# Sliding-window attention scores: key and query layout over 128 partitions, paired row-tile matmuls, and the score banks

A Trainium2 kernel in raw Bass, reviewed for correctness before it was run.

## The reference

~~~python
import math
import jax, jax.numpy as jnp
from jax import lax
import numpy as np
D_MODEL = 1024
BATCH = 1
SEQ = 512
DEPTH = 2
CHUNK = 64
N_MIXERS = 2
N_SSD_LAYERS = (DEPTH + 1) // 2
N_SWA_LAYERS = DEPTH // 2
EPS = 1e-6
D_FF = 4 * D_MODEL
SSD_HEAD_DIM = 64
SSD_INNER = (3 * D_MODEL) // 2
SSD_HEADS = SSD_INNER // SSD_HEAD_DIM
SSD_GROUPS = 4
SSD_STATE = 128
SSD_CONV = 4
SSD_GN = SSD_GROUPS * SSD_STATE
SSD_CONV_DIM = SSD_INNER + 2 * SSD_GN
SSD_IN = SSD_INNER + SSD_CONV_DIM + SSD_HEADS
SWA_HEAD_DIM = 64
SWA_Q_HEADS = D_MODEL // SWA_HEAD_DIM
SWA_KV_HEADS = 4
SWA_WINDOW = 128
SWA_WINDOW_CHUNKS = SWA_WINDOW // CHUNK
SWA_Q_WIDTH = SWA_Q_HEADS * SWA_HEAD_DIM
SWA_KV_WIDTH = SWA_KV_HEADS * SWA_HEAD_DIM
SWA_IN = SWA_Q_WIDTH + 2 * SWA_KV_WIDTH
MEM_TOKENS = 256
MEM_HEADS = 4
MEM_HEAD_DIM = 128
MEM_WIDTH = MEM_HEADS * MEM_HEAD_DIM
REL_BUCKETS = 32
REL_MAX_DIST = 128
kernel_name = "hybrid_ssd_swa_sink_memxattn_trunk"
def rmsnorm(x, g):
    xf = x.astype(jnp.float32)
    y = xf * lax.rsqrt(jnp.mean(xf * xf, axis=-1, keepdims=True) + EPS)
    return (y * g.astype(jnp.float32)).astype(x.dtype)
def causal_depthwise_conv(x, w, b):
    k = w.shape[0]
    c = x.shape[-1]
    y = lax.conv_general_dilated(x, w[:, None, :].astype(x.dtype), window_strides=(1,),
                                 padding=[(k - 1, 0)],
                                 dimension_numbers=("NWC", "WIO", "NWC"),
                                 feature_group_count=c)
    return y + b.astype(x.dtype)
def ssd_chunked_scan(xh, dt, A, Bm, Cm):
    b, s = xh.shape[:2]
    nc = s // CHUNK
    r = SSD_HEADS // SSD_GROUPS
    f32 = jnp.float32
    X = (xh.astype(f32) * dt[..., None]).reshape(b, nc, CHUNK, SSD_GROUPS, r, SSD_HEAD_DIM)
    dA = (dt * A).reshape(b, nc, CHUNK, SSD_GROUPS, r)
    Bc = Bm.astype(f32).reshape(b, nc, CHUNK, SSD_GROUPS, SSD_STATE)
    Cc = Cm.astype(f32).reshape(b, nc, CHUNK, SSD_GROUPS, SSD_STATE)
    cs = jnp.cumsum(dA, axis=2)
    causal = jnp.tril(jnp.ones((CHUNK, CHUNK), dtype=bool))[None, None, :, :, None, None]
    seg = cs[:, :, :, None] - cs[:, :, None, :]
    Lmat = jnp.exp(jnp.where(causal, seg, -jnp.inf))
    CB = jnp.einsum("bclgn,bcsgn->bclsg", Cc, Bc)
    y_diag = jnp.einsum("bclsgr,bcsgrp->bclgrp", CB[..., None] * Lmat, X)
    decay_states = jnp.exp(cs[:, :, -1:] - cs)
    states = jnp.einsum("bclgn,bclgrp->bcgrpn", Bc, X * decay_states[..., None])
    chunk_decay = jnp.exp(cs[:, :, -1])
    def step(h, inp):
        dec, st = inp
        return dec[..., None, None] * h + st, h
    h0 = jnp.zeros((b, SSD_GROUPS, r, SSD_HEAD_DIM, SSD_STATE), f32)
    _, prev = lax.scan(step, h0, (jnp.moveaxis(chunk_decay, 1, 0), jnp.moveaxis(states, 1, 0)))
    prev = jnp.moveaxis(prev, 0, 1)
    y_off = jnp.einsum("bclgn,bcgrpn->bclgrp", Cc, prev) * jnp.exp(cs)[..., None]
    return (y_diag + y_off).reshape(b, s, SSD_HEADS, SSD_HEAD_DIM)
def ssd_mixer(zxbcdt, conv_w, conv_b, dt_bias, A_log, D_skip, gate_norm):
    b, s = zxbcdt.shape[:2]
    z = zxbcdt[..., :SSD_INNER]
    xBC = zxbcdt[..., SSD_INNER:SSD_INNER + SSD_CONV_DIM]
    dt_raw = zxbcdt[..., SSD_INNER + SSD_CONV_DIM:]
    xBC = jax.nn.silu(causal_depthwise_conv(xBC, conv_w, conv_b))
    xh = xBC[..., :SSD_INNER].reshape(b, s, SSD_HEADS, SSD_HEAD_DIM)
    Bm = xBC[..., SSD_INNER:SSD_INNER + SSD_GN].reshape(b, s, SSD_GROUPS, SSD_STATE)
    Cm = xBC[..., SSD_INNER + SSD_GN:].reshape(b, s, SSD_GROUPS, SSD_STATE)
    dt = jax.nn.softplus((dt_raw + dt_bias).astype(jnp.float32))
    A = -jnp.exp(A_log.astype(jnp.float32))
    y = ssd_chunked_scan(xh, dt, A, Bm, Cm)
    y = y + D_skip.astype(jnp.float32)[:, None] * xh.astype(jnp.float32)
    y = y.reshape(b, s, SSD_INNER) * jax.nn.silu(z.astype(jnp.float32))
    yg = y.reshape(b, s, SSD_GROUPS, SSD_INNER // SSD_GROUPS)
    yg = yg * lax.rsqrt(jnp.mean(yg * yg, axis=-1, keepdims=True) + EPS)
    y = yg.reshape(b, s, SSD_INNER) * gate_norm.astype(jnp.float32)
    return y.astype(zxbcdt.dtype)
def t5_bucket(rel):
    nb = REL_BUCKETS // 2
    max_exact = nb // 2
    base = jnp.where(rel > 0, nb, 0)
    n = jnp.abs(rel)
    large = max_exact + (jnp.log(jnp.maximum(n, 1).astype(jnp.float32) / max_exact)
                         / math.log(REL_MAX_DIST / max_exact) * (nb - max_exact)).astype(jnp.int32)
    large = jnp.minimum(large, nb - 1)
    return base + jnp.where(n < max_exact, n, large)
def swa_sink_attention(q, k, v, sinks, rel_bias):
    b, s = q.shape[:2]
    nc = s // CHUNK
    g = SWA_Q_HEADS // SWA_KV_HEADS
    band = SWA_WINDOW_CHUNKS * CHUNK
    pad = band - CHUNK
    qb = q.reshape(b, nc, CHUNK, SWA_KV_HEADS, g, SWA_HEAD_DIM)
    kp = jnp.pad(k, ((0, 0), (pad, 0), (0, 0), (0, 0)))
    vp = jnp.pad(v, ((0, 0), (pad, 0), (0, 0), (0, 0)))
    kb = jnp.concatenate([kp[:, w * CHUNK:w * CHUNK + s].reshape(b, nc, CHUNK, SWA_KV_HEADS, SWA_HEAD_DIM)
                          for w in range(SWA_WINDOW_CHUNKS)], axis=2)
    vb = jnp.concatenate([vp[:, w * CHUNK:w * CHUNK + s].reshape(b, nc, CHUNK, SWA_KV_HEADS, SWA_HEAD_DIM)
                          for w in range(SWA_WINDOW_CHUNKS)], axis=2)
    scores = jnp.einsum("bcqkgd,bcjkd->bkgcqj", qb, kb,
                        preferred_element_type=jnp.float32) * (SWA_HEAD_DIM ** -0.5)
    qi = jnp.arange(CHUNK)[:, None]
    kj = jnp.arange(band)[None, :]
    bucket = t5_bucket((kj - pad) - qi)
    bias = jnp.transpose(rel_bias.astype(jnp.float32)[bucket], (2, 0, 1))
    scores = scores + bias.reshape(SWA_KV_HEADS, g, CHUNK, band)[None, :, :, None]
    key_pos = jnp.arange(nc)[:, None] * CHUNK - pad + jnp.arange(band)[None, :]
    valid = (key_pos >= 0)[None, None, None, :, None, :]
    scores = jnp.where(valid, scores, -jnp.inf)
    sink = sinks.astype(jnp.float32).reshape(1, SWA_KV_HEADS, g, 1, 1, 1)
    m = jnp.maximum(jnp.max(scores, axis=-1, keepdims=True), sink)
    p = jnp.exp(scores - m)
    denom = jnp.sum(p, axis=-1, keepdims=True) + jnp.exp(sink - m)
    p = (p / denom).astype(v.dtype)
    out = jnp.einsum("bkgcqj,bcjkd->bcqkgd", p, vb)
    return out.reshape(b, s, SWA_Q_WIDTH)
def memory_cross_attention(q_flat, mem_kv):
    b, s = q_flat.shape[:2]
    q = q_flat.reshape(b, s, MEM_HEADS, MEM_HEAD_DIM)
    mk = mem_kv[..., :MEM_WIDTH].reshape(b, -1, MEM_HEADS, MEM_HEAD_DIM)
    mv = mem_kv[..., MEM_WIDTH:].reshape(b, -1, MEM_HEADS, MEM_HEAD_DIM)
    sc = jnp.einsum("bshd,bmhd->bhsm", q, mk, preferred_element_type=jnp.float32) * (MEM_HEAD_DIM ** -0.5)
    p = jax.nn.softmax(sc, axis=-1).astype(mv.dtype)
    return jnp.einsum("bhsm,bmhd->bshd", p, mv).reshape(b, s, MEM_WIDTH)
def squared_relu_mlp(u, w_up, w_down):
    return jnp.square(jax.nn.relu(u @ w_up)) @ w_down
def setup_inputs(seed: int = 0) -> dict:
    key = jax.random.key(seed)
    ks = jax.random.split(key, 32)
    f32 = jnp.float32
    def nrm(k, shape, scale):
        return jax.random.normal(k, shape, f32) * scale
    def gain(k, shape):
        return 1.0 + 0.02 * jax.random.normal(k, shape, f32)
    dt0 = jnp.exp(jax.random.uniform(ks[5], (N_SSD_LAYERS, SSD_HEADS), f32,
                                     math.log(1e-3), math.log(1e-1)))
    return {
        "x": nrm(ks[0], (BATCH, SEQ, D_MODEL), 1.0),
        "mem": nrm(ks[1], (BATCH, MEM_TOKENS, D_MODEL), 1.0),
        "ssd_w_in": nrm(ks[2], (N_SSD_LAYERS, D_MODEL, SSD_IN + MEM_WIDTH), D_MODEL ** -0.5),
        "ssd_conv_w": nrm(ks[3], (N_SSD_LAYERS, SSD_CONV, SSD_CONV_DIM), SSD_CONV ** -0.5),
        "ssd_conv_b": nrm(ks[4], (N_SSD_LAYERS, SSD_CONV_DIM), 0.02),
        "ssd_dt_bias": dt0 + jnp.log(-jnp.expm1(-dt0)),
        "ssd_A_log": jnp.log(jax.random.uniform(ks[6], (N_SSD_LAYERS, SSD_HEADS), f32, 1.0, 16.0)),
        "ssd_D": gain(ks[7], (N_SSD_LAYERS, SSD_HEADS)),
        "ssd_gate_norm": gain(ks[8], (N_SSD_LAYERS, SSD_INNER)),
        "ssd_w_out": nrm(ks[9], (N_SSD_LAYERS, SSD_INNER + MEM_WIDTH, D_MODEL), (SSD_INNER + MEM_WIDTH) ** -0.5),
        "swa_w_in": nrm(ks[10], (N_SWA_LAYERS, D_MODEL, SWA_IN + MEM_WIDTH), D_MODEL ** -0.5),
        "swa_sinks": nrm(ks[11], (N_SWA_LAYERS, SWA_Q_HEADS), 0.5),
        "swa_w_out": nrm(ks[12], (N_SWA_LAYERS, SWA_Q_WIDTH + MEM_WIDTH, D_MODEL), (SWA_Q_WIDTH + MEM_WIDTH) ** -0.5),
        "rel_bias": nrm(ks[13], (REL_BUCKETS, SWA_Q_HEADS), 0.5),
        "mem_norm": gain(ks[14], (DEPTH, D_MODEL)),
        "w_mem_kv": nrm(ks[15], (DEPTH, D_MODEL, 2 * MEM_WIDTH), D_MODEL ** -0.5),
        "norm_mix_pre": gain(ks[16], (DEPTH, D_MODEL)),
        "norm_mix_post": gain(ks[17], (DEPTH, D_MODEL)),
        "norm_mlp_pre": gain(ks[18], (DEPTH, D_MODEL)),
        "norm_mlp_post": gain(ks[19], (DEPTH, D_MODEL)),
        "w_up": nrm(ks[20], (DEPTH, D_MODEL, D_FF), D_MODEL ** -0.5),
        "w_down": nrm(ks[21], (DEPTH, D_FF, D_MODEL), D_FF ** -0.5),
    }
def reference(x, mem, ssd_w_in, ssd_conv_w, ssd_conv_b, ssd_dt_bias, ssd_A_log, ssd_D,
              ssd_gate_norm, ssd_w_out, swa_w_in, swa_sinks, swa_w_out, rel_bias,
              mem_norm, w_mem_kv, norm_mix_pre, norm_mix_post, norm_mlp_pre, norm_mlp_post,
              w_up, w_down):
    b, s = x.shape[:2]
    h = x
    for i in range(DEPTH):
        j = i // N_MIXERS
        mem_kv = rmsnorm(mem, mem_norm[i]) @ w_mem_kv[i]
        u = rmsnorm(h, norm_mix_pre[i])
        if i % N_MIXERS == 0:
            proj = u @ ssd_w_in[j]
            y_mix = ssd_mixer(proj[..., :SSD_IN], ssd_conv_w[j], ssd_conv_b[j], ssd_dt_bias[j],
                              ssd_A_log[j], ssd_D[j], ssd_gate_norm[j])
            y_mem = memory_cross_attention(proj[..., SSD_IN:], mem_kv)
            w_out = ssd_w_out[j]
        else:
            proj = u @ swa_w_in[j]
            q = proj[..., :SWA_Q_WIDTH].reshape(b, s, SWA_Q_HEADS, SWA_HEAD_DIM)
            k = proj[..., SWA_Q_WIDTH:SWA_Q_WIDTH + SWA_KV_WIDTH].reshape(b, s, SWA_KV_HEADS, SWA_HEAD_DIM)
            v = proj[..., SWA_Q_WIDTH + SWA_KV_WIDTH:SWA_IN].reshape(b, s, SWA_KV_HEADS, SWA_HEAD_DIM)
            y_mix = swa_sink_attention(q, k, v, swa_sinks[j], rel_bias)
            y_mem = memory_cross_attention(proj[..., SWA_IN:], mem_kv)
            w_out = swa_w_out[j]
        mixed = jnp.concatenate([y_mix, y_mem], axis=-1) @ w_out
        h = h + rmsnorm(mixed, norm_mix_post[i])
        f = squared_relu_mlp(rmsnorm(h, norm_mlp_pre[i]), w_up[i], w_down[i])
        h = h + rmsnorm(f, norm_mlp_post[i])
    return h
_drawn_inputs = setup_inputs
def setup_inputs(seed=0):
    import zlib
    import numpy as np
    out = dict(_drawn_inputs(seed))
    spreads = {}
    factors = {'ssd_D': 30.753,
     'ssd_gate_norm': 3.814,
     'swa_sinks': 26.293,
     'mem_norm': 8.0,
     'norm_mix_post': 3.111,
     'norm_mlp_pre': 3.383,
     'norm_mlp_post': 3.557,
     'rel_bias': 8.0}
    for name, (base, spread) in spreads.items():
        noise = np.random.default_rng([zlib.crc32(name.encode()), seed]).standard_normal(out[name].shape)
        drawn = base * np.exp(spread * noise) if base else spread * noise
        out[name] = __import__('jax').numpy.asarray(drawn.astype(out[name].dtype))
    for name, factor in factors.items():
        out[name] = (out[name] * factor).astype(out[name].dtype)
    return out
~~~

## The kernel before

This version passed the check below.

Parts that the change does not touch are left out, as marked.

~~~python
import math
from contextlib import ExitStack
import numpy as np
import concourse.bass as bass
from concourse import mybir
F32 = mybir.dt.float32
F32R = mybir.dt.float32r
ALU = mybir.AluOpType
ACT = mybir.ActivationFunctionType
AX = mybir.AxisListType
P = 128
T, D, FF, M = 512, 1024, 4096, 256
KT, NT, MT = D // P, T // P, M // P
EPS = 1e-6
HD, SH, SG, SR = 64, 24, 4, 6
SI = SH * HD
XBC = SI + 2 * SG * P
TAPS = 4
C_DT, C_QM0 = SI + XBC, SI + XBC + SH
QH, KVH, CH = 16, 4, 64
NCH = T // CH
MH = 4
NBUCKET, REL = 32, 192
LOOK = 3
WARM = 20
B_GRP = (0, 3, 5, 7)
B_C = 1
B_Z = (2, 4, 6)
G_Z = 3
B_Q0, N_Q0 = 8, 8
B_MEM, N_MEM = 9, 9
B_W0, N_W0 = 13, 13
B_F0, N_F0 = 17, 15
B_KV, N_KV = 33, 27
B_QA, N_QA = 34, 28
B_QB, N_QB = 35, 29
# ... lines 37 to 39 left out
N_PANELS = 4 * (B_F1 + 16)
ARENA = 211968
U_AT = 93
POOL = 83456
R_RAW, R_ABS, R_E, R_1E, R_LN, R_E1, R_T, R_Q, R_DT, R_DA, R_CS, R_AFT, R_TOT, R_A = range(14)
R_SUM, R_AFTDT = R_E, R_1E
U_MEM = [8, 16]
U0 = [None, 0, 24, 32, 40]
UNITS = NT * SG
UNIT_START = (10, 12, 14, 17, 20, 22, 25, 28, 30, 33, 36, 38, 41, 44, 46, 49)
UNIT_AT = {p: v for v, p in enumerate(UNIT_START)}
CONV_IN = {1: 0, 2: 1, 4: 2, 6: 3, 8: 4}
MEM_AT = {29 + 11 * i + r: (i, r) for i in range(2) for r in range(4)}
Y0_SLOT = {(44 + f, 0): f for f in range(9)} | {(53, 2): 9, (54, 0): 10, (54, 1): 11}
MA_STEP = {(53, 1): 0, (54, 0): 1, (54, 3): 2, (55, 2): 3, (56, 1): 4, (57, 0): 5, (57, 2): 6, (58, 0): 7}
# ... lines 55 to 66 left out
W_FIRST = {1: 0, 2: 1}
W_TURN = {6 + 2 * u: u for u in range(2 * NCH)}
W_LAST = 38
Q_OUT = {14: 0, 16: 1}
QM_OUT = {30: 0, 32: 1}
M_FIRST = (38, 39)
M_TURN = {41 + n: n for n in range(2 * MH)}
M_LAST = 50
# ... lines 75 to 81 left out
def build(nc, a, out):
    ctx = ExitStack()
    with ctx:
        def sem(name):
            return ctx.enter_context(nc.semaphore(name))
        base = (nc.sbuf_base + 31) // 32 * 32
        ctx.enter_context(nc.sbuf_tensor("arena", [P, ARENA // 4], F32))
# ... lines 89 to 151 left out
        csT = put("csT", [NT * SH, P], F32, 91.5)
        csrow = [put(f"csrow{i}", [P, SR, P], F32, 63 + 3 * i) for i in range(3)]
        xtok = [put(f"xtok{i}", [P, 512], F32, 72 + 2 * i) for i in range(2)]
        Kseg = put("Kseg", [P, SR, P], F32, 76)
        DI = put("DI", [P, SR, P], F32, 79)
        CBm = put("CBm", [P, P], F32, 82)
        Xdec = [put(f"Xdec{i}", [P, SR, HD], F32, 82.5 + 1.5 * i) for i in range(2)]
        yoff = put("yoff", [P, SR * HD], F32, 85.5)
        yacc = put("yacc", [P, SR * HD], F32, 87)
        ysq = put("ysq", [P, SR * HD], F32, 88.5)
        state = put("state", [P, SR, HD], F32, 90)
        mp0 = [put(f"mp0{i}", [P, 2, M], F32, U_AT + 24 + 2 * i) for i in range(2)]
        mpT0 = [put(f"mpT0{i}", [P, MT, T], F32, U_AT + 4 * i) for i in range(2)]
        ymhi0 = put("ymhi0", [P, MH, T], F32R, 72)
        ymlo0 = put("ymlo0", [P, MH, T], F32R, 80)
        Y0_AT = (56, 40, 44, 32, 36, 48, 52, 24, 28, 60, 64, 68)
        y0hi = [put(f"y0hi{f}", [P, T], F32R, at0) for f, at0 in enumerate(Y0_AT)]
        y0lo = [put(f"y0lo{f}", [P, T], F32R, at0 + 2) for f, at0 in enumerate(Y0_AT)]
        o0 = put("o0", [P, NT, 512], F32, 0)
        g_post = put("g_post", [P, D], F32, 8)
        g_pre = put("g_pre", [P, D], F32, 12)
        sq = [put(f"sq{i}", [P, T], F32, 16 + 2 * i) for i in range(2)]
        junk = put("junk", [P, D], F32, 16)
        og = [put(f"og{i}", [P, 512], F32, 20 + 2 * i) for i in range(2)]
        u_tok = put("u_tok", [P, D], F32, 88)
        hidhi = put("hidhi", [P, 4, 4, T], F32R, 24)
        hidlo = put("hidlo", [P, 4, 4, T], F32R, 56)
        kT = put("kT", [CH, KVH, T], F32, 0)
        V = put("V", [P, NT, KVH * CH], F32, 8)
        V2 = put("V2", [P, NT, KVH * CH], F32, 12)
        qmT1 = put("qmT1", [P, MH, T], F32, 16)
        y1hi = put("y1hi", [P, 8, T], F32R, 24)
        y1lo = put("y1lo", [P, 8, T], F32R, 40)
        qT = put("qT", [CH, QH // 2, NCH, 2, CH], F32, 56)
        mp1 = [put(f"mp1{i}", [P, 2, M], F32, 108 + 2 * i) for i in range(2)]
        ymhi1 = put("ymhi1", [P, MH, T], F32R, 56)
        ymlo1 = put("ymlo1", [P, MH, T], F32R, 64)
        pT = [nc.alloc_sbuf_tensor_at(f"pT{i}", [P, 4, 2, CH], F32, offset=kv_at + 8192 + 2048 * i)
              for i in range(2)]
        mpT1 = [put(f"mpT1{i}", [P, MT, T], F32, 116 + 4 * i) for i in range(2)]
        bias = nc.alloc_sbuf_tensor_at("bias", [P, 8, P], F32, offset=kv_at)
        satt = nc.alloc_sbuf_tensor_at("satt", [P, 6, 64], F32, offset=small_at)
        sc = [nc.alloc_sbuf_tensor_at("sc0", [P, 4, P], F32, offset=small_at + 2048),
              put("sc1", [P, 4, P], F32, 90)]
        g_mem, g_mix_pre = ([par[:, 16 * j + 8 * i:16 * j + 8 * i + 8] for i in range(2)] for j in range(2))
        g_gate = par[:, 32:44]
        conv_w = par[:, 92:172].rearrange("p (w c) -> p w c", w=TAPS)
        conv_b = par[:, 172:192]
        def channels(o):
            return [16, 17, 18, 19] if o == 1 else [3 * max(o - 1, 0) + x for x in range(3)] + [12 + max(o - 1, 0)]
        G = [ctx.enter_context(nc.psum_tensor(f"G{i}", [P, 512], F32)) for i in range(4)]
        X = [ctx.enter_context(nc.psum_tensor(f"X{i}", [P, 512], F32)) for i in range(4)]
        BM = [X[0], X[2], X[1], X[3]]
        U_BANK = [(G[0], G[1]), (G[2], G[3]), (G[0], G[1]), (X[2], X[3])]
        N_F = (N_F0, N_F1)
        N_OUT = (N_W0, N_F0 + 10, N_W1, N_F1 + 10)
        F_DOWN = (F_W0, F_F0 + 9, F_W1, F_F1 + 9)
        E_OUT = (4 * B_W0 + 8, 4 * B_F0 + 56, 4 * B_W1 + 6, 4 * B_F1 + 56)
        E_NORM = (4 * B_W0 + 16, 4 * B_F0 + 64, 4 * B_W1 + 12, 4 * B_F1 + 64)
        raw_in = [sem(f"raw_in{i}") for i in range(2)]
        raw_b_in = [sem(f"raw_b_in{i}") for i in range(2)]
# ... lines 213 to 259 left out
        skew = nc.dram_tensor("bias_rows", (QH, CH * REL), F32, kind="Internal").ap()
        cs_rows = nc.dram_tensor("cs_rows", (UNITS, SR * P), F32, kind="Internal").ap()
# ... lines 262 to 268 left out
        def _(sp):
            def load(src, blk, q):
                if not (isinstance(blk, int) and 4 * blk + q < 2):
                    sp.wait_ge(lo_done, 4 * blk + q - 1)
                sp.dma_start(raw[q % 2][:, :, :], src).then_inc(raw_in[q % 2], 16)
            def view(w, c0, groups):
                return w[:, c0:c0 + 512 * groups].rearrange("(q k p) (j n) -> q j p k n", k=2, p=P, n=512)
# ... lines 276 to 361 left out
            for n in range(12):
                load(v[n % 6, n // 6], B_W1 + n // 4, n % 4)
                if n == 7:
                    sp.wait_ge(a_o, 2 * NCH)
                    gains("norm_mix_post", "norm_mlp_pre", 1, 1)
            mlp(1, B_F1)
# ... lines 368 to 425 left out
        def _(act):
# ... lines 427 to 438 left out
            def ahead(blk, qs=range(4)):
                for q in qs:
                    hi(blk + (q + LOOK) // 4, (q + LOOK) % 4)
            def token_rms(t, src, junk):
                act.activation(junk, src, ACT.Square, accum_out=tok_rms[:, 0, t:t + 1]).then_inc(tok_sq, 1)
                act.wait_ge(tok_sq, t + 1)
                act.activation(tok_rms[:, 1, t:t + 1], tok_rms[:, 0, t:t + 1], ACT.Sqrt, bias=eps[:, 0:1],
# ... lines 446 to 490 left out
            def memory_exp(i, mp, B, n):
# ... lines 492 to 494 left out
                for t in range(2):
                    j = 2 * n + t
                    act.activation(mp[n % 2][:, t, :], B[n % 2][:, M * t:M * t + M], ACT.Exp,
                                   bias=msum[:, 1, j:j + 1], accum_out=msum[:, 2, j:j + 1]).then_inc(ma_exp, 1)
            def memory_step(i, mp, mpT, yh, B, n, next_panel):
                h, tp = divmod(n, 2)
# ... lines 501 to 520 left out
            def conv_out(o, n):
                for b, ch in enumerate(channels(o)):
# ... lines 523 to 526 left out
                    act.activation(conv[b][:, :], G[b][:, :], ACT.Identity, scale=conv_w[:, TAPS - 1, ch:ch + 1],
                                   bias=conv_b[:, ch:ch + 1]).then_inc(bank_free[b], 1)
            def conv_tanh(o, b0):
                if b0 == 2:
# ... lines 531 to 564 left out
            def first_steps(blk, q):
# ... lines 566 to 593 left out
                elif (blk, q) == (2, 0):
                    act.wait_ge(rel_mm, 1)
                    act.activation(rel_t[:, :], X[3][0:QH, 256:256 + REL], ACT.Copy).then_inc(rel_sb, 1)
                elif (blk, q) == (4, 2):
                    act.wait_ge(rel_sb, 1)
                    act.dma_start(skew.rearrange("h (q r) -> h q r", r=REL),
                                  rel_t[:, :].unsqueeze(1).to_broadcast([QH, CH, REL])).then_inc(rel_out, 16)
                    act.dma_start(sink_row[:, :], a["swa_sinks"].to_broadcast([P, QH])).then_inc(sink_in, 16)
            def panel(p, next_panel=None):
                v = UNIT_AT.get(p - 3)
# ... lines 604 to 629 left out
            for blk in range(B_W0):
# ... lines 631 to 642 left out
                elif blk == B_Q0:
                    act.wait_ge(xbc_done, 20)
                    for b in range(4):
                        group_ready(act, N_Q0, 4 * B_Q0 + 4, b)
                        act.activation(qmT0[:, b, :], G[b][:, :], ACT.Copy,
                                       scale=float(P) ** -0.5).then_inc(bank_free[b], 1)
            def mixer_out_panel(q):
                todo = (B_W0 + q // 4, (q % 4,))
# ... lines 651 to 669 left out
            def bias_rows():
# ... lines 671 to 673 left out
                for s in range(2):
                    act.dma_start(bias[CH * s:CH * s + CH, :, :], rowsv[s][:, :, 0:P]).then_inc(bias_in, 16)
            def first_squares(m, src):
                for t in range(NT):
                    if m % 2 == 0:
# ... lines 679 to 794 left out
                act.wait_ge(panel_done, 4 * B_KV + 4)
                act.activation(V[:, 2 + t, :], X[1][:, 256 * t:256 * t + 256], ACT.Copy).then_inc(half_v, 1)
            for b in (2, 3):
                act.wait_ge(bank_free[b], F_KV + 1)
            act.wait_ge(half_v, 2)
            act.dma_start(V2[0:CH, 1:NT, :], V[CH:P, 0:NT - 1, :]).then_inc(v2_done, 16)
            act.dma_start(V2[CH:P, 1:NT, :], V[0:CH, 1:NT, :]).then_inc(v2_done, 16)
            def w_exp(u):
                w = P if u % NCH else CH
                act.wait_ge(a_neg, u + 1)
                act.activation(satt[:, 2, 4 * u:4 * u + 4], satt[:, 4, 4 * u:4 * u + 4], ACT.Exp).then_inc(a_exp, 1)
                for r in range(4):
                    act.activation(sc[u % 2][:, r, 0:w], sc[u % 2][:, r, 0:w], ACT.Exp,
                                   bias=satt[:, 1, 4 * u + r:4 * u + r + 1],
                                   accum_out=satt[:, 3, 4 * u + r:4 * u + r + 1]).then_inc(a_exp, 1)
            def w_out(u):
                hf, c = divmod(u, NCH)
                act.wait_ge(a_o, u + 1)
                act.activation(y1hi[:, 4 * hf:4 * hf + 4, CH * c:CH * c + CH],
                               X[3][:, 0:256].rearrange("p (r q) -> p r q", r=4), ACT.Copy).then_inc(a_hi, 1)
            def w_turned(u):
                w = P if u % NCH else CH
                act.wait_ge(a_tr, u + 1)
                act.activation(pT[u % 2][0:w, :, :, :],
                               X[2][0:w, :].rearrange("p (r s q) -> p r s q", r=4, s=2), ACT.Copy).then_inc(a_pT, 1)
            def queries(n, blk, j, b):
                group_ready(act, n, 4 * blk + 4, b)
                for s in range(2):
                    half = slice(CH * s, CH * s + CH)
                    cp = act.activation(qT[:, 4 * j + b, :, s, :],
                                        G[b][half, :].rearrange("p (c q) -> p c q", q=CH), ACT.Copy)
                cp.then_inc(bank_free[b], 1)
            def memory_queries(b):
                group_ready(act, N_Q1, 4 * B_Q1 + 4, b)
                act.activation(qmT1[:, b, :], G[b][:, :], ACT.Copy,
                               scale=float(P) ** -0.5).then_inc(bank_free[b], 1)
            def attention_panel(blk, q):
                todo = (blk, (q,))
                first = 4 * (4 * blk + q - SLOT0)
                if first == 0:
                    ahead(*todo)
                    todo = None
                for slot in range(first, first + 4):
                    if W_FIRST.get(slot) == 0:
                        w_exp(0)
                    u = W_TURN.get(slot)
                    if u is not None:
                        if u + 1 < 2 * NCH:
                            w_exp(u + 1)
                        if todo is not None:
                            ahead(*todo)
                            todo = None
                        if u >= 1:
                            w_out(u - 1)
                        w_turned(u)
                    if slot == W_LAST:
                        w_out(2 * NCH - 1)
# ... lines 852 to 877 left out
        def _(dve):
# ... lines 879 to 889 left out
            def ahead(blk, qs=range(4)):
                for q in qs:
                    lo(blk + (q + LOOK) // 4, (q + LOOK) % 4)
            def token_norm(t, src, dst):
                dve.wait_ge(tok_root, t + 1)
                link(dve.reciprocal(tok_rms[:, 2, t:t + 1], tok_rms[:, 1, t:t + 1]))
                dve.tensor_scalar(dst, src, tok_rms[:, 2, t:t + 1], None, ALU.mult).then_inc(tok_norm, 1)
            def u0_lo(k):
                dve.wait_ge(uhi_ready, k + 1)
# ... lines 899 to 980 left out
            def z_out(j):
                n = B_Z[j]
                for b in range(4):
                    dve.wait_ge(z_tanh, 4 * j + b + 1)
                    dve.scalar_tensor_tensor(out=sz[:, b, j, :], in0=tanh[b % 2][:, :], scalar=1.0,
                                             in1=G[b][:, :], op0=ALU.add, op1=ALU.mult).then_inc(bank_free[b], 1)
            def convolve_pair(o, b0, n):
                for b in (b0, b0 + 1):
                    dve.wait_ge(bank_free[b], n + 1)
                for x, w in enumerate((2, 1, 0)):
                    for b in (b0, b0 + 1):
# ... lines 992 to 995 left out
                        dve.scalar_tensor_tensor(out=c, in0=xconv[o][:, b, 0:T - (TAPS - 1 - w)],
                                                 scalar=conv_w[:, w, ch:ch + 1], in1=c, op0=ALU.mult,
                                                 op1=ALU.add).then_inc(conv_ready if w == 0 else conv_step, 1)
            def silu_pair(o, b0):
                for b in (b0, b0 + 1):
                    dve.wait_ge(x_tanh, 4 * o + b + 1)
                    dve.scalar_tensor_tensor(out=xconv[o][:, b, :], in0=tanh[b % 2][:, :], scalar=1.0,
                                             in1=conv[b][:, :], op0=ALU.add, op1=ALU.mult).then_inc(xbc_done, 1)
            def unit_masked(v):
                if v >= 1:
# ... lines 1006 to 1023 left out
            def unit_state(v):
# ... lines 1025 to 1033 left out
                else:
                    dve.wait_ge(s_decayed, decs(v))
                    dve.tensor_tensor(state[:, :, :], new, state[:, :, :], ALU.add).then_inc(s_state, 1)
            def unit_gate(v):
                g, c = divmod(v, NT)
# ... lines 1039 to 1127 left out
            def first_bias(m):
                dve.wait_ge(ss0_done, 4 * m + 4)
                dve.tensor_scalar(stat[:, 1, 4 * m:4 * m + 4], stat[:, 0, 4 * m:4 * m + 4], 1.0 / D, EPS,
                                  ALU.mult, ALU.add).then_inc(bias0_done, 1)
            def gained(m, t):
                c = 4 * m + t
# ... lines 1134 to 1137 left out
            def add_out(m, t):
# ... lines 1139 to 1147 left out
                dve.scalar_tensor_tensor(out=h[:, t, 0:512], in0=o0[:, t, :], scalar=stat[:, 4, c:c + 1],
                                         in1=h[:, t, 0:512], op0=ALU.mult, op1=ALU.add).then_inc(h_half, 1)
                dve.wait_ge(og1_done, c + 1)
                dve.scalar_tensor_tensor(out=h[:, t, 512:1024], in0=og[t % 2][:, :], scalar=stat[:, 4, c:c + 1],
                                         in1=h[:, t, 512:1024], op0=ALU.mult, op1=ALU.add).then_inc(h_done, 1)
            def scaled(m, t):
                c = 4 * m + t
# ... lines 1155 to 1202 left out
            def mlp(i, f0, blk):
                def half_relu(b, src):
                    return dve.tensor_scalar(og[b % 2][:, 0:256], src, 0.0, None, ALU.max)
                def half_hid_lo(x, b):
# ... lines 1207 to 1240 left out
                    hid_lo(3)
                m = 2 * i + 1
                for f in range(2):
                    with dve.Fori(1 - f, 4) as j:
                        up(f, j)
                    n, b0 = N_F[i] + 6 * f + 4, blk + 8 * f + 4
                    ahead(b0)
                    ahead(b0 + 1)
                    if f == 0:
                        ahead(b0 + 2)
                        ahead(b0 + 3)
                    else:
                        for t in range(NT):
                            group_ready(dve, n, 4 * b0 + 8, t)
                            dve.wait_ge(bank_free[t], f0 + 5)
                            dve.tensor_tensor(o0[:, t, :], G[t][:, :], o0[:, t, :], ALU.add).then_inc(bank_free[t], 1)
                        dve.wait_ge(g_post_in, 16 * (m + 1))
                        for t in range(NT):
                            dve.wait_ge(ss0_done, 4 * m + t + 1)
                            dve.tensor_tensor(o0[:, t, :], o0[:, t, :], g_post[:, 0:512], ALU.mult).then_inc(og_done, 1)
                        first_bias(m)
                        ahead(b0 + 2)
                        ahead(b0 + 3, (0,))
            out_proj(B_W0, 8, 0, B_F0)
            mlp(0, F_F0, B_F0)
            boundary(1, B_KV)
            def keys(x, b, src, sem_):
                for s in range(2):
                    half = slice(CH * s, CH * s + CH)
                    tt = dve.tensor_copy(kT[:, 2 * b + s, 256 * x:256 * x + 256], src[half, 256 * b:256 * b + 256])
                tt.then_inc(sem_, 1)
            for b in range(2):
                dve.wait_ge(half_ready, 4 + 2)
                keys(0, b, G[2], bank_free[b])
            ahead(B_KV, (1, 2, 3))
            for b in range(2):
                dve.wait_ge(out_ready, 3 * N_KV + 2)
                keys(1, b, X[0], half_k)
            def queries(n, blk, j, b):
                group_ready(dve, n, 4 * blk + 4, b)
                for s in range(2):
                    half = slice(CH * s, CH * s + CH)
                    tt = dve.tensor_copy(qT[:, 4 * j + b, :, s, :],
                                         G[b][half, :].rearrange("p (c q) -> p c q", q=CH))
                tt.then_inc(bank_free[b], 1)
            ahead(B_QA)
            for b in (0, 2):
                queries(N_QA, B_QA, 0, b)
            dve.wait_ge(sink_in, 16)
            for s in range(2):
                half = slice(CH * s, CH * s + CH)
                link(dve.tensor_copy(sinkb[half, 0, :], sink_row[half, :].rearrange("p (r s) -> p r s", s=2)[:, :, s]))
            link(dve.tensor_scalar(sinkb[:, 1, :], sinkb[:, 0, :], -1.0, None, ALU.mult))
            dve.wait_ge(bias_in, 32)
            def w_scores(u):
                hf, c = divmod(u, NCH)
                w = P if c > 0 else CH
                cols, heads = slice(4 * u, 4 * u + 4), slice(4 * hf, 4 * hf + 4)
                dve.wait_ge(a_s, u + 1)
                if u >= 2:
                    dve.wait_ge(a_tr, u - 1)
                s = X[u % 2][:, :].rearrange("p (r n) -> p r n", r=4)
                dve.scalar_tensor_tensor(out=sc[u % 2][:, :, 0:w], in0=s[:, :, 0:w], scalar=float(CH) ** -0.5,
                                         in1=bias[:, heads, P - w:P], op0=ALU.mult, op1=ALU.add).then_inc(a_sb, 1)
                dve.wait_ge(a_sb, u + 1)
                link(dve.tensor_reduce(satt[:, 0, cols], sc[u % 2][:, :, 0:w], AX.X, ALU.max))
                link(dve.scalar_tensor_tensor(out=satt[:, 1, cols], in0=satt[:, 0, cols], scalar=-1.0,
                                              in1=sinkb[:, 1, heads], op0=ALU.mult, op1=ALU.min))
                dve.tensor_tensor(satt[:, 4, cols], satt[:, 1, cols], sinkb[:, 0, heads], ALU.add).then_inc(a_neg, 1)
            def w_norm(u):
                w = P if u % NCH else CH
                cols = slice(4 * u, 4 * u + 4)
                dve.wait_ge(a_exp, 5 * u + 5)
                link(dve.tensor_tensor(satt[:, 5, cols], satt[:, 2, cols], satt[:, 3, cols], ALU.add))
                link(dve.reciprocal(satt[:, 5, cols], satt[:, 5, cols]))
                dve.tensor_tensor(sc[u % 2][:, :, 0:w], sc[u % 2][:, :, 0:w],
                                  satt[:, 5, cols].unsqueeze(2).to_broadcast([P, 4, w]), ALU.mult).then_inc(a_p, 1)
            def w_lo(u):
                hf, c = divmod(u, NCH)
                where = (slice(None), slice(4 * hf, 4 * hf + 4), slice(CH * c, CH * c + CH))
                dve.wait_ge(a_hi, u + 1)
                dve.tensor_tensor(y1lo[where], X[3][:, 0:256].rearrange("p (r q) -> p r q", r=4),
                                  y1hi[where].bitcast(F32), ALU.subtract).then_inc(a_lo, 1)
            def attention_panel(blk, q):
                todo = (blk, (q,))
                first = 4 * (4 * blk + q - SLOT0)
                if first == 0:
                    ahead(*todo)
                    todo = None
                for slot in range(first, first + 4):
                    if W_FIRST.get(slot) == 0:
# ... lines 1332 to 1366 left out
        def _(pe):
            def gemm(n, blk, panels, form, x_wait, free, q0=0, total=None, after_bank=None, go_on=False):
                total = total or panels
                for q in range(panels):
# ... lines 1371 to 1374 left out
                    for b in range(4):
# ... lines 1376 to 1383 left out
                        if b == 3:
                            mm.then_inc(panel_done, 1)
                        elif q == total - 1:
                            mm.then_inc(out_ready, 1)
                        if after_bank is not None:
                            after_bank(q, b)
            def bank(f):
                return lambda b: pe.wait_ge(bank_free[b], f)
            def last_panels(n, blk, total, form, x_wait, q0, after):
                for t in range(NT):
                    for x, q in enumerate(range(total - 4, total)):
# ... lines 1395 to 1403 left out
                        if t == NT - 1:
                            mm.then_inc(panel_done, 1)
                        elif x == 3:
                            mm.then_inc(out_ready, 1)
                        after(t, x)
            def turn_u(m, t, f):
# ... lines 1410 to 1431 left out
            def split(m, n, blk, form, f):
                for half in range(2):
                    for q in range(4):
                        if half == 0:
                            pe.wait_ge(lo_done, 4 * blk + q + 1)
                        if q == 0:
                            pe.wait_ge(ulo_ready, U0[m + 2] + 4 * half + 4)
                            if half == 1:
                                pe.wait_ge(og1_done, 4 * m + 2)
                        for b in range(4):
# ... lines 1442 to 1445 left out
                            if half == 0 and q == 3:
                                mm.then_inc(half_ready, 1)
                            elif half == 1 and b == 3:
                                mm.then_inc(panel_done, 1)
                            elif half == 1 and q == 3:
                                mm.then_inc(out_ready, 1)
                            if half == 0 and (q, b) == (2, 0):
                                turn_u(m, 2, f)
                            elif half == 0 and (q, b) == (3, 0):
                                turn_u(m, 3, f)
            def half_bank(half, b):
                return (G[2 + b // 2] if half == 0 else X[b // 2])[:, 256 * (b % 2):256 * (b % 2) + 256]
            def half_still(half, b, s, k, kt):
                o = half_bank(half, b)
                cols, toks = slice(P * b, P * b + P), slice(256 * half, 256 * half + 256)
                return [(o, whi[s][:, k, cols], uhi[:, kt, toks], b % 2 == 0),
                        (o, whi[s][:, k, cols], ulo[:, kt, toks], False),
                        (o, wlo[s][:, k, cols], uhi[:, kt, toks], False)]
            def half_keys_values(half, b, s, k, kt):
                if b < 2:
                    return half_still(half, b, s, k, kt)
# ... lines 1467 to 1522 left out
            def memory_scores(i, q, B, n):
# ... lines 1524 to 1526 left out
                for t in range(2):
                    rows = slice(P * (2 * tp + t), P * (2 * tp + t) + P)
                    mm = pe.matmul(B[tp][:, M * t:M * t + M], q[:, h, rows], memKT[i][:, h, :],
                                   start=True, stop=True)
                mm.then_inc(ma_s, 1)
            def memory_values(i, mpT, B, h):
                pe.wait_ge(ma_pT, 8 * i + 2 * h + 2)
                if 4 * i + h >= 1:
                    pe.wait_ge(ma_lo, 4 * i + h)
                for mt in range(MT):
                    mm = pe.matmul(B[3][:, :], memV[i][:, mt, P * h:P * h + P], mpT[h % 2][:, mt, :],
                                   start=(mt == 0), stop=(mt == MT - 1))
                mm.then_inc(ma_o, 1)
            def memory_step(i, mp, mpT, q, B, n):
                h, tp = divmod(n, 2)
# ... lines 1542 to 1564 left out
            def within(v):
# ... lines 1566 to 1573 left out
                pe.matmul(X[2][:, 384:512], xgrp[g][:, 3, chunk], xC[:, g, chunk],
                          start=True, stop=True).then_inc(s_cb, 1)
            def from_state(v):
                g, c = divmod(v, NT)
# ... lines 1578 to 1581 left out
                pe.matmul(X[0][:, 0:384], xC[:, g, P * c:P * c + P],
                          state[:, :, :].rearrange("p h d -> p (h d)"), start=True, stop=True).then_inc(s_off, 1)
            def to_state(v):
                if v % NT == NT - 1:
# ... lines 1586 to 1588 left out
                pe.matmul(X[2][:, 0:384], xtok[v % 2][:, 384:512],
                          Xdec[sts(v) % 2][:, :, :].rearrange("p h d -> p (h d)"),
                          start=True, stop=True).then_inc(s_st, 1)
            def outputs(v):
                pe.wait_ge(s_m, v + 1)
                if v >= 1:
                    pe.wait_ge(s_gated, v)
                for h in range(SR):
                    mm = pe.matmul(X[1][:, HD * h:HD * h + HD], csrow[v % 3][:, h, :], xtok[v % 2][:, HD * h:HD * h + HD],
                                   start=True, stop=True)
                mm.then_inc(s_y, 1)
            def y0_tile(f):
                pe.wait_ge(gate_done, 4 * (f // 3) + 4)
# ... lines 1602 to 1619 left out
            def first_steps(p, b):
                if (p, b) == (3, 1):
                    pe.wait_ge(rel_in, 32)
                    pe.wait_ge(ulo_ready, KT)
                    pe.matmul(X[3][0:QH, 256:256 + REL], rb[:, :], onehot[:, :],
                              start=True, stop=True).then_inc(rel_mm, 1)
                elif (p, b) == (3, 3):
                    pe.wait_ge(dtlo_done, 1)
                    for k in range(KT):
                        for x, (st, mv) in enumerate(((dthi, uhi), (dthi, ulo), (dtlo, uhi))):
                            mm = pe.matmul(X[1][0:SH, :], st[:, k, :], mv[:, k, :],
                                           start=(k == 0 and x == 0), stop=(k == KT - 1 and x == 2))
                    mm.then_inc(dt_mm, 1)
                elif (p, b) == (4, 1):
                    pe.wait_ge(dt_copied, 1)
# ... lines 1635 to 1638 left out
                elif (p, b) == (5, 3):
                    pe.wait_ge(consts, 4)
                    pe.wait_ge(dt_dve, 12)
                    for x, st in enumerate((upper, after, ones)):
                        pe.matmul(X[1][:, NT * SH * x:NT * SH * (x + 1)], st[:, :], small[:, R_DA, :],
                                  start=True, stop=True).then_inc(cs_mm, 1)
                elif (p, b) == (6, 3):
                    pe.wait_ge(cs_raw, 1)
# ... lines 1647 to 1724 left out
            def mlp(i, f0, blk):
                def hid_of(kt, rows):
                    return hidhi[:, kt // 4, kt % 4, rows], hidlo[:, kt // 4, kt % 4, rows]
                split(2 * i, N_F[i], blk, half_still, f0)
                for f in range(2):
                    def hid_wait(kt):
                        pe.wait_ge(hid_done, 32 * i + 16 * f + max(kt + 1, 4))
                    with pe.Fori(1 - f, 4) as j:
                        gemm(N_F[i] + 6 * f + j, blk + 8 * f + j, 4, weights_still(u_of), u_wait(U0[2 * i + 2]),
                             bank(f0 + 5 * f + j))
                    n, b0 = N_F[i] + 6 * f + 4, blk + 8 * f + 4
                    gemm(n, b0, 8, tokens_still(hid_of, G), hid_wait, bank(f0 + 5 * f + 4))
                    if f == 0:
                        pe.wait_ge(half_free, 4 * i + 4)
                        pe.wait_ge(ulo_ready, U0[2 * i + 2] + 8)
                        gemm(n + 1, b0 + 2, 8, tokens_still(hid_of, X), hid_wait, lambda b: None)
                    else:
                        gemm(n + 1, b0 + 2, 4, tokens_still(hid_of, X), hid_wait, lambda b: None, total=8, go_on=True)
                        last_panels(n + 1, b0 + 2, 8, tokens_still(hid_of, X), hid_wait, 0,
                                    turn_behind(2 * i + 1, f0 + 10))
            mlp(0, F_F0, B_F0)
            split(1, N_KV, B_KV, half_keys_values, F_KV)
            gemm(N_QA, B_QA, 4, weights_still(u_of), u_wait(U0[3]), bank(F_QA))
            def w_scores(u):
                hf, c = divmod(u, NCH)
                if u % NCH == 0:
                    for x in range(4):
                        pe.wait_ge(bank_free[x], F_QA + hf + 1)
                if u >= 2:
                    pe.wait_ge(a_sb, u - 1)
                w = P if c > 0 else CH
                for r in range(4):
                    kv = (4 * hf + r) // 2
                    st = qT[:, 4 * hf + r, c, :, :].rearrange("p s q -> p (s q)")
                    mm = pe.matmul(X[u % 2][:, P * r:P * r + w], st, kT[:, kv, CH * c + CH - w:CH * c + CH],
                                   start=True, stop=True)
                mm.then_inc(a_s, 1)
            def w_values(u):
                hf, c = divmod(u, NCH)
                w = P if c > 0 else CH
                pe.wait_ge(a_pT, u + 1)
                if u >= 1:
                    pe.wait_ge(a_lo, u)
                if u == 2:
                    pe.wait_ge(v2_done, 32)
                vals = V if c % 2 or c == 0 else V2
                for g in range(2):
                    kv = 2 * hf + g
                    for s in range(2):
                        mm = pe.matmul(X[3][CH * s:CH * s + CH, P * g:P * g + P],
                                       vals[0:w, c // 2, CH * kv:CH * kv + CH],
                                       pT[u % 2][0:w, 2 * g:2 * g + 2, s, :], start=True, stop=True)
                mm.then_inc(a_o, 1)
            def w_transposes(u):
                w = P if u % NCH else CH
                pe.wait_ge(a_p, u + 1)
                if u >= 1:
                    pe.wait_ge(a_pT, u)
                for r in range(4):
                    tr = pe.transpose(X[2][0:w, P * r:P * r + P], sc[u % 2][:, r, 0:w], ident[:, :])
                tr.then_inc(a_tr, 1)
            def attention_behind(blk):
                def after_bank(q, b):
# ... lines 1788 to 1803 left out
                    if slot == M_FIRST[0]:
                        for x in range(4):
                            pe.wait_ge(bank_free[x], F_Q1 + 1)
                        pe.wait_ge(a_sb, 2 * NCH)
                        memory_scores(1, qmT1, X, 0)
                    elif slot == M_FIRST[1]:
                        memory_scores(1, qmT1, X, 1)
                    n = M_TURN.get(slot)
                    if n is not None:
                        if n == 0:
                            pe.wait_ge(a_pT, 2 * NCH)
                        if n == 2:
                            pe.wait_ge(a_lo, 2 * NCH)
                        memory_step(1, mp1, mpT1, qmT1, X, n)
                    if slot == M_LAST:
# ... lines 1819 to 1826 left out
            def y1_wait(kt):
                if kt < 8:
                    pe.wait_ge(a_lo, NCH * (1 + kt // 4))
                else:
                    pe.wait_ge(ma_lo, 4 + kt - 8 + 1)
# ... lines 1832 to 1839 left out
_INS = ["x", "mem", "ssd_w_in", "ssd_conv_w", "ssd_conv_b", "ssd_dt_bias", "ssd_A_log", "ssd_D",
        "ssd_gate_norm", "ssd_w_out", "swa_w_in", "swa_sinks", "swa_w_out", "rel_bias", "mem_norm",
        "w_mem_kv", "norm_mix_pre", "norm_mix_post", "norm_mlp_pre", "norm_mlp_post", "w_up", "w_down"]
def kernel(**inputs):
# ... lines 1844 to 1849 left out
    aps = {name: nc.dram_tensor(f"in_{name}", v.shape, mybir.dt.from_np(v.dtype), kind="ExternalInput").ap()
           for name, v in given.items()}
    out = nc.dram_tensor("out", (1, T, D), F32, kind="ExternalOutput").ap()
# ... lines 1853 to 1856 left out
~~~

## The change

The score matmuls contract over only 64 channels, so half of the array's rows sat idle. The change stores keys and queries over all 128 partitions, with the even kv head of each half in partitions 0-63 and the odd one in 64-127. Consecutive score matmuls then use different row tiles and can run side by side. The two row tiles write separate PSUM banks, `X[0]` and `X[1]`, and the Vector engine reads both banks for each unit. Key evacuation also becomes one full-height copy instead of two half-height ones.

~~~diff
--- before.py
+++ after.py
@@ -175,15 +175,15 @@
         og = [put(f"og{i}", [P, 512], F32, 20 + 2 * i) for i in range(2)]
         u_tok = put("u_tok", [P, D], F32, 88)
         hidhi = put("hidhi", [P, 4, 4, T], F32R, 24)
         hidlo = put("hidlo", [P, 4, 4, T], F32R, 56)
-        kT = put("kT", [CH, KVH, T], F32, 0)
+        kT = put("kT", [P, KVH // 2, T], F32, 0)
         V = put("V", [P, NT, KVH * CH], F32, 8)
         V2 = put("V2", [P, NT, KVH * CH], F32, 12)
         qmT1 = put("qmT1", [P, MH, T], F32, 16)
         y1hi = put("y1hi", [P, 8, T], F32R, 24)
         y1lo = put("y1lo", [P, 8, T], F32R, 40)
-        qT = put("qT", [CH, QH // 2, NCH, 2, CH], F32, 56)
+        qT = put("qT", [P, QH // 4, NCH, 2, CH], F32, 56)
         mp1 = [put(f"mp1{i}", [P, 2, M], F32, 108 + 2 * i) for i in range(2)]
         ymhi1 = put("ymhi1", [P, MH, T], F32R, 56)
         ymlo1 = put("ymlo1", [P, MH, T], F32R, 64)
         pT = [nc.alloc_sbuf_tensor_at(f"pT{i}", [P, 4, 2, CH], F32, offset=kv_at + 8192 + 2048 * i)
@@ -818,11 +818,12 @@
                 act.activation(pT[u % 2][0:w, :, :, :],
                                X[2][0:w, :].rearrange("p (r s q) -> p r s q", r=4, s=2), ACT.Copy).then_inc(a_pT, 1)
             def queries(n, blk, j, b):
                 group_ready(act, n, 4 * blk + 4, b)
+                kv = slice(CH * (b // 2), CH * (b // 2) + CH)
                 for s in range(2):
                     half = slice(CH * s, CH * s + CH)
-                    cp = act.activation(qT[:, 4 * j + b, :, s, :],
+                    cp = act.activation(qT[kv, 2 * j + b % 2, :, s, :],
                                         G[b][half, :].rearrange("p (c q) -> p c q", q=CH), ACT.Copy)
                 cp.then_inc(bank_free[b], 1)
             def memory_queries(b):
                 group_ready(act, N_Q1, 4 * B_Q1 + 4, b)
@@ -1264,12 +1265,9 @@
             out_proj(B_W0, 8, 0, B_F0)
             mlp(0, F_F0, B_F0)
             boundary(1, B_KV)
             def keys(x, b, src, sem_):
-                for s in range(2):
-                    half = slice(CH * s, CH * s + CH)
-                    tt = dve.tensor_copy(kT[:, 2 * b + s, 256 * x:256 * x + 256], src[half, 256 * b:256 * b + 256])
-                tt.then_inc(sem_, 1)
+                dve.tensor_copy(kT[:, b, 256 * x:256 * x + 256], src[:, 256 * b:256 * b + 256]).then_inc(sem_, 1)
             for b in range(2):
                 dve.wait_ge(half_ready, 4 + 2)
                 keys(0, b, G[2], bank_free[b])
             ahead(B_KV, (1, 2, 3))
@@ -1277,11 +1275,12 @@
                 dve.wait_ge(out_ready, 3 * N_KV + 2)
                 keys(1, b, X[0], half_k)
             def queries(n, blk, j, b):
                 group_ready(dve, n, 4 * blk + 4, b)
+                kv = slice(CH * (b // 2), CH * (b // 2) + CH)
                 for s in range(2):
                     half = slice(CH * s, CH * s + CH)
-                    tt = dve.tensor_copy(qT[:, 4 * j + b, :, s, :],
+                    tt = dve.tensor_copy(qT[kv, 2 * j + b % 2, :, s, :],
                                          G[b][half, :].rearrange("p (c q) -> p c q", q=CH))
                 tt.then_inc(bank_free[b], 1)
             ahead(B_QA)
             for b in (0, 2):
@@ -1298,11 +1297,15 @@
                 cols, heads = slice(4 * u, 4 * u + 4), slice(4 * hf, 4 * hf + 4)
                 dve.wait_ge(a_s, u + 1)
                 if u >= 2:
                     dve.wait_ge(a_tr, u - 1)
-                s = X[u % 2][:, :].rearrange("p (r n) -> p r n", r=4)
-                dve.scalar_tensor_tensor(out=sc[u % 2][:, :, 0:w], in0=s[:, :, 0:w], scalar=float(CH) ** -0.5,
-                                         in1=bias[:, heads, P - w:P], op0=ALU.mult, op1=ALU.add).then_inc(a_sb, 1)
+                for g in range(2):
+                    s = X[g][:, 0:256].rearrange("p (r n) -> p r n", r=2)
+                    biased = dve.scalar_tensor_tensor(out=sc[u % 2][:, 2 * g:2 * g + 2, 0:w], in0=s[:, :, 0:w],
+                                                      scalar=float(CH) ** -0.5,
+                                                      in1=bias[:, 4 * hf + 2 * g:4 * hf + 2 * g + 2, P - w:P],
+                                                      op0=ALU.mult, op1=ALU.add)
+                biased.then_inc(a_sb, 1)
                 dve.wait_ge(a_sb, u + 1)
                 link(dve.tensor_reduce(satt[:, 0, cols], sc[u % 2][:, :, 0:w], AX.X, ALU.max))
                 link(dve.scalar_tensor_tensor(out=satt[:, 1, cols], in0=satt[:, 0, cols], scalar=-1.0,
                                               in1=sinkb[:, 1, heads], op0=ALU.mult, op1=ALU.min))
@@ -1749,16 +1752,17 @@
                 hf, c = divmod(u, NCH)
                 if u % NCH == 0:
                     for x in range(4):
                         pe.wait_ge(bank_free[x], F_QA + hf + 1)
-                if u >= 2:
-                    pe.wait_ge(a_sb, u - 1)
+                if u >= 1:
+                    pe.wait_ge(a_sb, u)
                 w = P if c > 0 else CH
-                for r in range(4):
-                    kv = (4 * hf + r) // 2
-                    st = qT[:, 4 * hf + r, c, :, :].rearrange("p s q -> p (s q)")
-                    mm = pe.matmul(X[u % 2][:, P * r:P * r + w], st, kT[:, kv, CH * c + CH - w:CH * c + CH],
-                                   start=True, stop=True)
+                for r in range(2):
+                    for g in range(2):
+                        kv = slice(CH * g, CH * g + CH)
+                        st = qT[kv, 2 * hf + r, c, :, :].rearrange("p s q -> p (s q)")
+                        mm = pe.matmul(X[g][:, P * r:P * r + w], st, kT[kv, hf, CH * c + CH - w:CH * c + CH],
+                                       start=True, stop=True)
                 mm.then_inc(a_s, 1)
             def w_values(u):
                 hf, c = divmod(u, NCH)
                 w = P if c > 0 else CH
~~~

## The check

The check is the build for the chip, then a run in the instruction-level simulator with its race detector on. The run must end, and the outputs must be finite and agree with the reference within bounds. The ways it can end:

A. it passes
B. a data race: two accesses to the same memory (SBUF, PSUM or DRAM) that nothing orders, a PSUM bank conflict among them
C. a semaphore race: a wait that different increments can meet, or an increment or clear that is not ordered with a wait and can change what the wait sees
D. deadlock or hang: instructions wait on each other for ever, whether the build finds the cycle, the simulator stops, or the run times out
E. NaN or inf turns up in an output or on the way
F. wrong values: finite, but they differ from the reference by more than the check allows
G. a read of memory that was never written or still holds another tile's data, or an access out of bounds
H. the build refuses the kernel: no space, an operand or instruction that the hardware rules do not allow, or a check of the builder such as low-precision accumulation
I. the chip stops the program with an error

## The review, before the run

**Head mapping.** Bank `b` of query group `j` holds pair 4j+b, whose kv head is 2j + b//2.
- The copies put it at `qT[kv, 2 * j + b % 2, ...]`, with the partition half chosen by b//2.
- `kT[:, b, ...]` takes all 128 rows, so half g of slot hf is kv head 2·hf+g.
- The matmul pairs `qT[kv, 2 * hf + r, c]` with `kT[kv, hf, ...]`, which is pair 4hf+2g+r against head 2hf+g. This is correct.
- The output at `X[g][:, P*r:...]` goes to `sc[..., 2g+r, ...]` with bias pair 4hf+2g+r. This is the order that `w_values` expects in `pT[..., 2 * g:2 * g + 2, s, :]`.

**First chunk.** At c=0, w=64. The matmuls write columns 0-63 of each 128-column slot, and DVE reads `s[:, :, 0:w]` only. There is no unwritten read.

**PSUM reuse.** Each unit now fills both X[0] and X[1], so the old alternation is gone.
- The wait became `pe.wait_ge(a_sb, u)` for u≥1.
- `a_sb` rises once per unit, on the second DVE operation, so `a_sb`≥u means units 0..u-1 have been read from both banks.
- An increment on only the last of two same-engine operations is the pattern that the old `keys` and `queries` already used.
- Before unit 0, X[0] was read by DVE for keys and X[1] by ACT for V. The four `bank_free[x]` waits at `u % NCH == 0` follow both in engine order.
- After unit 15, `memory_scores` still waits for `a_sb` at 16, which covers both banks.

**Row tiles and banks.** The Trainium skill's PSUM page says that two row tiles writing one bank × quadrant collide. Here rows 0-63 write only X[0] and rows 64-127 only X[1]. Both operands of each matmul start at the same partition, 0 or 64. The single `a_s` increment is on the last matmul, and matmuls complete in order.

**Deadlock.** This is the place of least trust, because PE now waits on DVE one unit sooner and some schedule lines are not shown.
- At slot 2, PE scores(1) needs DVE scores(0), which DVE issues at slot 1. That needs `a_s`≥1 and its earlier `ahead`.
- `LOOK = 3` with slots indexed by q implies four weight slots, so that `ahead` needs the previous panel, which is finished.
- At turn u, PE scores(u+2) presumably needs DVE scores(u+1). That needs `a_s`≥u+2 and `a_tr`≥u, both from PE turn u-1.
- DVE cannot have `w_lo(u-1)` ahead of scores(u+1): ACT runs `w_exp(u + 1)` before `w_out(u - 1)`, so the old version would already have hung.
- At slots 14 and 16, the query copies should use banks already finished at slots 12-15. No cycle is visible.

**SBUF overlap.** Offsets are in KiB.
- `kT` shrinks from 0-8 to 0-4 and `qT` from 56-88 to 56-72, now on all partitions.
- The earlier owners `o0` and `hidlo` were full-height, so their old ordering still applies.
- `ymhi1`/`ymlo1` at 56-72 now also overlap the second half's queries. They are written only after `ma_o`, which PE increments after score unit 15.
- Group j=1 writes indices 2 and 3 while units 0-7 read 0 and 1. These are disjoint.
- `sc[u % 2]` is still protected by `a_tr`≥u-1.

**Counts.** `keys` still increments its semaphore once per call, and `queries` once per bank. Sixteen units give sixteen `a_s` and sixteen `a_sb`.

**Legality and numerics.** Copies across partition halves existed before (64→0), and starts at 0 and 64 are legal. The biased add has one PSUM and one SBUF input, so the rule on two PSUM inputs does not bite. The same 64 fp32 products are summed. Residual doubt is whether the builder derives row position 64 for fp32 operands; `w_values` already relies on a derived column position.

Chances: A 87%, B 3%, C 1%, D 4%, E 0.5%, F 1.5%, G 1%, H 1.5%, I 0.5%.

Forecast: A.

## The result

The version passed the check. It also gave the right result on a Trainium2 chip.

## An earlier try

An earlier version of this change failed with a data race:

~~~text
PsumBankConflict: PSUM bank conflict (core 0): DVE READ(X0) and the earlier PE WRITE(X0) both use PSUM bank 4, partitions 0-31, and nothing orders them: the earlier instruction is PE instruction #3968 and engine DVE is only synchronized with PE instructions through #3959. Two engines may not access one 2048-byte PSUM bank within the same 32-partition quadrant at the same time, reads included and whether or not their bytes overlap (here partitions 0-127 on PE and 0-127 on DVE): the bank is one single-ported RAM per partition and the hardware does not arbitrate. On trn2 the NEFF runs to completion and NRT reports TRAINIUM_NC_ERROR_TYPE_PSUM_COLLISION (NRT_EXEC_COMPLETED_WITH_ERR, code 1004), a colliding read can return corrupted data and a colliding Activation or DVE write is mostly dropped; measured for every pairing of a PE write, an Activation read or write and a DVE read or write in one block, clean across quadrants and across banks. Order the two with a semaphore wait, or put them on different banks. (neuron-cc's scheduler fences such pairs, in a pass concourse does not run; Tile serializes the accesses to each PSUM bank.)
[cut]
~~~

From that version to this one:

~~~diff
--- before.py
+++ after.py
@@ -1293,19 +1293,19 @@
             dve.wait_ge(bias_in, 32)
             def w_scores(u):
                 hf, c = divmod(u, NCH)
                 w = P if c > 0 else CH
                 cols, heads = slice(4 * u, 4 * u + 4), slice(4 * hf, 4 * hf + 4)
                 dve.wait_ge(a_s, u + 1)
                 if u >= 2:
                     dve.wait_ge(a_tr, u - 1)
                 for g in range(2):
-                    s = X[g][:, 256 * (u % 2):256 * (u % 2) + 256].rearrange("p (r n) -> p r n", r=2)
+                    s = X[g][:, 0:256].rearrange("p (r n) -> p r n", r=2)
                     biased = dve.scalar_tensor_tensor(out=sc[u % 2][:, 2 * g:2 * g + 2, 0:w], in0=s[:, :, 0:w],
                                                       scalar=float(CH) ** -0.5,
                                                       in1=bias[:, 4 * hf + 2 * g:4 * hf + 2 * g + 2, P - w:P],
                                                       op0=ALU.mult, op1=ALU.add)
                 biased.then_inc(a_sb, 1)
                 dve.wait_ge(a_sb, u + 1)
                 link(dve.tensor_reduce(satt[:, 0, cols], sc[u % 2][:, :, 0:w], AX.X, ALU.max))
                 link(dve.scalar_tensor_tensor(out=satt[:, 1, cols], in0=satt[:, 0, cols], scalar=-1.0,
                                               in1=sinkb[:, 1, heads], op0=ALU.mult, op1=ALU.min))
@@ -1747,27 +1747,26 @@
                                     turn_behind(2 * i + 1, f0 + 10))
             mlp(0, F_F0, B_F0)
             split(1, N_KV, B_KV, half_keys_values, F_KV)
             gemm(N_QA, B_QA, 4, weights_still(u_of), u_wait(U0[3]), bank(F_QA))
             def w_scores(u):
                 hf, c = divmod(u, NCH)
                 if u % NCH == 0:
                     for x in range(4):
                         pe.wait_ge(bank_free[x], F_QA + hf + 1)
-                if u >= 2:
-                    pe.wait_ge(a_sb, u - 1)
+                if u >= 1:
+                    pe.wait_ge(a_sb, u)
                 w = P if c > 0 else CH
                 for r in range(2):
                     for g in range(2):
                         kv = slice(CH * g, CH * g + CH)
-                        c0 = 256 * (u % 2) + P * r
                         st = qT[kv, 2 * hf + r, c, :, :].rearrange("p s q -> p (s q)")
-                        mm = pe.matmul(X[g][:, c0:c0 + w], st, kT[kv, hf, CH * c + CH - w:CH * c + CH],
+                        mm = pe.matmul(X[g][:, P * r:P * r + w], st, kT[kv, hf, CH * c + CH - w:CH * c + CH],
                                        start=True, stop=True)
                 mm.then_inc(a_s, 1)
             def w_values(u):
                 hf, c = divmod(u, NCH)
                 w = P if c > 0 else CH
                 pe.wait_ge(a_pT, u + 1)
                 if u >= 1:
                     pe.wait_ge(a_lo, u)
                 if u == 2:
~~~

## Which parts matter

Each of these was run through the same check:

- the change without its part at lines 179 to 179 (from `kT = put("kT", [CH, KVH, T], F32, 0)`) of the kernel before: was refused by the build ("AssertionError: tensor_copy partition size mismatch: AP[0] has 64 partitions, AP[1] has 128 partitions /   line 1857, in kernel: build(nc, aps, out) /   line 878, in build: @block.vector")
- the change without its part at lines 1268 to 1271 (from `for s in range(2):`) of the kernel before: was refused by the build ("AssertionError: tensor_copy partition size mismatch: AP[0] has 128 partitions, AP[1] has 64 partitions /   line 1860, in kernel: build(nc, aps, out) /   line 878, in build: @block.vector")
- the change without its part at lines 1302 to 1760 (from `s = X[u % 2][:, :].rearrange("p (r n) -> p r n", r=4)`) of the kernel before: was refused by the build ("IndexError: index 4 for dimension 1 is out of range [0, 4) for [128, 4, 8, 2, 64]. Note bass does not support negative indexing. /   line 1821, in _: gemm(N_Q1, B_Q1, 4, weights_still(u_of), u_wait(U0[3]), bank(F_Q1), after_bank=attention_behind(B_Q1)) /   line 1388, in gemm: after_bank(q, b)")

## Why

**Score banks between PE and DVE.** This was the riskiest place, and the earlier try decides it. That version alternated columns inside each bank (`c0 = 256 * (u % 2) + P * r`) and kept the old wait, `if u >= 2:` with `pe.wait_ge(a_sb, u - 1)`. That wait lets PE write unit u while DVE has not yet read unit u-1. In the kernel before this was sound, because `X[u % 2]` put neighbouring units in different banks. Once every unit writes both `X[0]` and `X[1]`, separate columns give no protection. The tool named `DVE READ(X0)` against `PE WRITE(X0)` on one bank, "whether or not their bytes overlap".

The passing version has `if u >= 1:` and `pe.wait_ge(a_sb, u)`. `a_sb` rises once per unit, on the second of the two biased adds. So a value of u means that units 0 to u-1 have been read from both banks. DVE's side is held by `dve.wait_ge(a_s, u + 1)`, with `a_s` on the last of the four matmuls.

The earlier try and this version also differ in the columns (`0:256`). The two edits were not run apart. By the tool's wording the wait is what removes the conflict. Fixed columns with the old wait would also let PE overwrite unread scores (not run).

**One count per unit.** Had `a_sb` been raised on the first add, the read of `X[1]` would have been left uncovered. Had both adds raised it, the wait would have been met about twice too early. Neither was run. After unit 15, `pe.wait_ge(a_sb, 2 * NCH)` still matches sixteen increments.

**Two row tiles.** Rows 0-63 write `X[0]` and rows 64-127 write `X[1]`, through `X[g][:, P * r:P * r + w]`. The Trainium skill's PSUM page says that writes from different row tiles to one bank and quadrant collide. Sending both g values to one bank is therefore the slip to fear (not run).

**Head order.** Bank b of group j holds pair 4j+b.
- The copy puts it in half b//2, index `2 * j + b % 2`.
- The matmul reads half g, index `2 * hf + r`, so it takes pair 4hf+2g+r.
- It meets key head 2hf+g through `kT[kv, hf, ...]`.
- The score slot is 2g+r and the bias row is `4 * hf + 2 * g` onward, which agree.

A swapped b//2 and b%2 would pair queries with wrong keys and give finite wrong values (not run).

**Layouts.** The runs with a part left out show that the pieces must move together.
- Without the new `kT` shape, or without the new `keys`, the build refused a `tensor_copy` of 64 against 128 partitions.
- Without the new score code, it refused index 4 of a dimension of size 4.

These are shape errors and say nothing about ordering.

**Reused SBUF.** `qT` now fills 56-72 KiB, so `ymlo1` (64-72) lies over the second half's queries. Those are last read by score unit 15. The memory-attention values follow it on PE, since PE waits for all sixteen `a_sb` before its first `memory_scores`.

**Not settled.** The passing run shows that the stricter wait causes no hang. Parts of the slot schedule are left out above, so the full argument cannot be read from the lines. No run above shows whether the kernel became faster.

## On a chip

The result states that this version gave the right result on a Trainium2 chip, so correctness there was seen and not only inferred. No run above shows whether the simulator would flag two PE row tiles writing one bank, since the printed conflict is between PE and DVE; the separate `X[g]` banks keep that case from arising between the score matmuls. Whether the row tiles really overlapped in time is also not shown.

## The review in hindsight

The review was right, and the deciding step was its section on PSUM reuse. It saw that "the old alternation is gone" and worked out that "`a_sb`≥u means units 0..u-1 have been read from both banks". That is exactly the order the earlier try lacked. It also checked that the two row tiles use different banks, and that `a_sb` still counts sixteen.

Two steps were weaker than they read. The deadlock paragraph rests on "presumably" for the slot at which PE issues a unit; those lines are left out, so this could not be closed. And "Copies across partition halves existed before (64→0)" covers only one direction. The new query copies also go from partitions 0-63 to 64-127, for s=0 with b=2 or 3. That direction is new for these copies, and the run accepted it.

## What to carry to other kernels

When a change makes every trip write banks that trips used to alternate between, check that the producer now waits until the trip just before has been read; here, with two banks, that moved the wait by one trip. Separate columns of one PSUM bank do not order PE against DVE, as the earlier try's bank conflict shows. When small contractions are packed into row tiles, give each row tile its own bank, since by the Trainium skill's PSUM page different row tiles may not write one bank at the same time, and check that the reader's semaphore counts once per trip, after the last bank is read. Re-derive the head index on the writer's and the reader's side whenever a layout folds heads into partitions.
